# A change to a kernel

A Trainium2 kernel in Tile. Each change is traced through the code before it is run; then its result is given, and at the end why.

## The inputs

From the reference program:

~~~python
D_MODEL = 1024
BATCH = 1
SEQ = 1024
DEPTH = 1
CHUNK = 64
N_MEM = 256
HEAD_DIM = 64
D_MIX = D_MODEL
FOX_HEADS = D_MIX // 2 // HEAD_DIM
CHK_HEADS = D_MIX // 2 // HEAD_DIM
D_FOX = FOX_HEADS * HEAD_DIM
D_CHK = CHK_HEADS * HEAD_DIM
LEFT_CHUNKS = 8
BAND = (LEFT_CHUNKS + 1) * CHUNK
MAX_REL = 128
N_REL = 2 * MAX_REL + 1
Q_BLOCK = 128
MEM_HEADS = 4
MEM_HEAD_DIM = D_MODEL // MEM_HEADS
D_FF = 4 * D_MODEL
EPS = 1e-6
D_IN = 3 * D_FOX + FOX_HEADS + 3 * D_CHK
kernel_name = 'hybrid_fox_chunkrel_memxattn_block'
_drawn_inputs = setup_inputs
def setup_inputs(seed: int = 0) -> dict:
    key = jax.random.key(seed)
    ks = jax.random.split(key, 24)
    f32 = jnp.float32
    def w(k, shape, fan_in):
        return jax.random.normal(k, shape, f32) * fan_in ** -0.5
    def gain(k, n):
        return 1.0 + 0.05 * jax.random.normal(k, (DEPTH, n), f32)
    return {
        'x': jax.random.normal(ks[0], (BATCH, SEQ, D_MODEL), f32),
        'mem': jax.random.normal(ks[1], (BATCH, N_MEM, D_MODEL), f32),
        'w_in': w(ks[2], (DEPTH, D_MODEL, D_IN), D_MODEL),
        'b_fgt': 3.0 + 0.1 * jax.random.normal(ks[3], (DEPTH, FOX_HEADS), f32),
        'rel_bias': 0.2 * jax.random.normal(ks[4], (DEPTH, CHK_HEADS, N_REL), f32),
        'g_fox_out': gain(ks[5], D_FOX),
        'g_chk_out': gain(ks[6], D_CHK),
        'w_out': w(ks[7], (DEPTH, D_MIX, D_MODEL), D_MIX),
        'g_mix_pre': gain(ks[8], D_MODEL),
        'g_mix_post': gain(ks[9], D_MODEL),
        'g_mem_kv': gain(ks[10], D_MODEL),
        'w_mq': w(ks[11], (DEPTH, D_MODEL, D_MODEL), D_MODEL),
        'w_mk': w(ks[12], (DEPTH, D_MODEL, D_MODEL), D_MODEL),
        'w_mv': w(ks[13], (DEPTH, D_MODEL, D_MODEL), D_MODEL),
        'w_mo': w(ks[14], (DEPTH, D_MODEL, D_MODEL), D_MODEL),
        'g_mem_pre': gain(ks[15], D_MODEL),
        'g_mem_post': gain(ks[16], D_MODEL),
        'w_ff1': w(ks[17], (DEPTH, D_MODEL, D_FF), D_MODEL),
        'w_ff2': w(ks[18], (DEPTH, D_FF, D_MODEL), D_FF),
        'g_ff_pre': gain(ks[19], D_MODEL),
        'g_ff_post': gain(ks[20], D_MODEL),
    }
def setup_inputs(seed=0):
    import zlib
    import numpy as np
    out = dict(_drawn_inputs(seed))
    spreads = {}
    factors = {}
    for name, (base, spread) in spreads.items():
        noise = np.random.default_rng([zlib.crc32(name.encode()), seed]).standard_normal(out[name].shape)
        drawn = base * np.exp(spread * noise) if base else spread * noise
        out[name] = __import__('jax').numpy.asarray(drawn.astype(out[name].dtype))
    for name, factor in factors.items():
        out[name] = (out[name] * factor).astype(out[name].dtype)
    return out
~~~

## The kernel

This version passes the check below. Parts that the changes do not touch are left out, as marked.

~~~python
import math
from contextlib import ExitStack
import concourse.bass as bass
import concourse.tile as tile
from concourse import mybir
from concourse.masks import make_identity
F32 = mybir.dt.float32
F32R = mybir.dt.float32r
BF16 = mybir.dt.bfloat16
AF = mybir.ActivationFunctionType
ALU = mybir.AluOpType
PSUM = bass.MemoryType.PSUM
DRAM = bass.MemoryType.DRAM
P = 128
S = 1024
D = 1024
KC = D // P
TB = S // P
# ... lines 19 to 21 left out
EPS = 1e-6
BIG = 1e30
# ... lines 24 to 27 left out
        self.flow, self.free = flow, [0.0] * n
    def ready(self, n=1):
        return len(self.free) >= n and sorted(self.free)[n - 1] <= self.flow.now
    def take(self):
        self.free.sort()
        self.free.pop(0)
    def give(self, at):
        self.free.append(at)
class Flow:
    def __init__(self):
        self.now = self.end = 0.0
        self.free = dict.fromkeys(("V", "S", "G", "D"), 0.0)
# ... lines 40 to 43 left out
    def put(self, eng, at, cost, call, then=None, level=0):
        self.count += 1
        self.waiting[eng].append((level, at, self.count, cost, call, then))
    def load(self, at, call, then=None, took=4.5):
        self.put("D", at, 0.55, call, then and (lambda end: then(end + took)))
    def chain(self, at, parts, then=None, level=2):
# ... lines 50 to 72 left out
        self.now = t
    def run(self, streams, more=lambda: False):
        heads = [[g, next(g, None)] for g in streams]
        idle = 0
        while any(h[1] for h in heads) or more():
            for pump in self.pumps:
                pump()
            for h in heads:
                if h[1] and h[1][1]():
                    cost = h[1][0]
                    self.end = self.now + cost + 0.2
                    h[1] = next(h[0], None)
                    self.upto(self.now + cost)
                    idle = 0
                    break
            else:
                idle += 1
                assert idle < 4000, "no step can be taken"
                self.upto(self.now + 0.05)
        last = self.now
        self.upto(math.inf)
        self.now = last
# ... lines 95 to 99 left out
def build(ctx, tc, nc, out, t):
    def pool(name, bufs=1, space=None, stack=ctx, **kw):
# ... lines 102 to 104 left out
    const = pool("const")
    small = pool("small", 4)
    wp = pool("w")
    up = pool("u4")
    psp = pool("ps", space=PSUM)
    dr = pool("dr", space=DRAM)
    def mm_tile(shape, name, tag="mm"):
        return psp.tile(shape, F32, tag=tag, bufs=2, name=name)
    def u4(name, shape, dt=F32R):
        return up.tile(list(shape), dt, tag="u4", bufs=30, name=name)
# ... lines 115 to 140 left out
    def mm3(ps, lh, ll, rh, rl, start, stop, more=False):
        nc.tensor.matmul(ps, lh, rh, start=start, stop=False, skip_group_check=more)
        nc.tensor.matmul(ps, lh, rl, start=False, stop=False, skip_group_check=more)
        nc.tensor.matmul(ps, ll, rh, start=False, stop=stop, skip_group_check=more)
# ... lines 145 to 149 left out
        nc.gpsimd.tensor_scalar(r, ss, EPS, None, op0=ALU.add)
# ... lines 151 to 156 left out
    def to_T(xa, xb, act, c0, name, tags=("tr", "tr")):
# ... lines 158 to 166 left out
        for k in range(0, KC, 2):
# ... lines 168 to 170 left out
            src = trs[k // 2].rearrange("p a q b -> p a (q b)")
            i, o = k // act.per, k % act.per
            dh = act.h[i][:, o:o + 2, c0:c0 + 256]
            nc.scalar.activation(dh, src, AF.Copy)
# ... lines 175 to 188 stand in the diff
    nc.vector.memset(o512, 1.0 / 512.0)
    ones = const.tile([1, P], F32, name="ones")
    nc.vector.memset(ones, 1.0)
    bfgt = const.tile([8, 1], F32, name="bfgt")
    gcol = const.tile([P, KC], F32, name="gcol")
    od = [[dr.tile([P, HT], F32, name=f"od{k}_{h}") for h in range(2)] for k in range(KC)]
    x1d = [dr.tile([P, D], F32, name=f"x1d{b}") for b in range(TB)]
    x2d = [dr.tile([P, D], F32, name=f"x2d{b}") for b in range(TB)]
# ... lines 197 to 212 left out
        junk = p1.tile([P, D], BF16, tag="ph", bufs=2, name=f"junk{b}")
# ... lines 214 to 218 left out
            rows.extend(p1.tile([8, 768], F32, tag="sp", bufs=5, name=k) for k in ("rrow", "rsrc"))
# ... lines 220 to 246 left out
        ps = mm_tile([P, n], f"v{g}_{kb}")
# ... lines 248 to 255 left out
    ORDER = (("c", 0), ("c", 1), ("f", 0), ("f", 1), ("f", 2), ("f", 3), ("c", 2), ("c", 3))
    HALVES = [(slice(a * 64, a * 64 + 64), slice(64 - a * 64, 128 - a * 64)) for a in range(2)]
    flow = Flow()
    free = {k: Tokens(flow, n) for k, n in
            dict(s=2, tr=2, pv=2, mm=2, sp=1, p=2, klo=4, bias=2, raw=2, w=0, u4=6,
                 q=4, mp=4, pt=1, xt=2, wq=0).items()}
    seen = {}
    def there(*keys):
        return all(flow.past(seen.get(k, math.inf)) for k in keys)
    def mark(key):
        return lambda at: seen.__setitem__(key, at)
# ... lines 267 to 271 left out
    class Stock:
        def __init__(self):
# ... lines 274 to 284 left out
            self.blocks += [(("mk", nb), t["w_mk"][nb], [P, KC, P]) for nb in range(KC)]
            self.blocks += [(("mv", nh, kp), row_pair(t["w_mv"], kp, nh), [P, 2, HT])
                            for nh in range(2) for kp in range(4)]
            pair = [P, 2, HT]
            self.blocks += [(("wo", g, nh, i), row_pair(t["w_out"], 2 * g + i, nh), pair)
                            for g in range(2) for nh in range(2) for i in range(2)]
            for th in range(2):
                self.blocks += [(("mq", th, h, nb), t["w_mq"][h * 2 + nb], [P, KC, P])
                                for h in range(4) for nb in range(2)]
# ... lines 294 to 299 stand in the diff
                    if b[0][:3] == ("mo", 1, 1):
                        self.home[b[0]] = "u4"
                    elif b[0][:2] != ("mo", 1):
                        self.home[b[0]] = ("w", "w", "wq")[turn % 3]
# ... lines 304 to 306 left out
        def load(self, n=1):
            for _ in range(n):
                key, src, shape = self.to_load.pop(0)
                raw = wp.tile(shape, F32, tag="wraw", bufs=3, name="wraw" + "_".join(map(str, key)))
                nc.sync.dma_start(raw, src)
                self.raw[key] = raw
                self.to_split.append(key)
        def hi(self, key):
            raw, nm = self.raw[key], "_".join(map(str, key))
            home, shape = self.home.get(key, "w"), list(raw.shape)
# ... lines 317 to 324 left out
        def lo(self, key, eng, half=None):
# ... lines 326 to 339 left out
        def done(self, key):
            home = self.home.get(key, "w")
            for _ in range(1 + (home == "u4")):
                free[home].give(flow.end)
        def pump(self):
            while self.to_load:
# ... lines 346 to 357 left out
                self.load()
                flow.put("D", flow.now, 0.55, lambda: None, lambda at, k=key: seen.__setitem__(("raw", k), at + 4.2))
            while self.to_split and there(("raw", self.to_split[0])):
                key = self.to_split[0]
                home = self.home.get(key, "w")
                n = 1 + (home == "u4")
                if not free[home].ready(n):
                    break
# ... lines 366 to 372 stand in the diff
                    last = lambda end: (seen.__setitem__(key, end), free["raw"].give(end))
                    if eng == "V":
                        flow.put(eng, at, 1.22, lambda: self.lo(key, e), last, 1)
                    else:
                        flow.put(eng, at, 1.3, lambda: self.lo(key, e, 0), lambda end: flow.put(
                            eng, end, 1.3, lambda: self.lo(key, e, 1), last, 2), 2)
                flow.put("S", flow.now, 1.06, lambda key=key: self.hi(key), halves, 2)
    def forget_gates():
        z, e, l, u = [p1.tile([8, S], F32, tag="sp", bufs=5, name=f"f{n}") for n in "zelu"]
        parts = []
        for g in range(2):
            tr = mm_tile([8, 4, P], f"ftr{g}", "tr")
            for j in range(4):
                nc.tensor.transpose(tr[:, j, :], fcol[:, g * 4 + j, :], ident)
            parts.append(("V", 0.75, lambda g=g, tr=tr: nc.vector.tensor_scalar(
                z[:, g * HT:(g + 1) * HT], tr.rearrange("p a b -> p (a b)"), bfgt, None, op0=ALU.add)))
        parts += [
            ("V", 0.7, lambda: nc.vector.tensor_scalar(l, z, -1.0, None, op0=ALU.mult)),
            ("V", 1.2, lambda: nc.vector.tensor_tensor(l, l, z, op=ALU.min)),
            ("S", 1.1, lambda: nc.scalar.activation(e, l, AF.Exp)),
            ("V", 0.7, lambda: nc.vector.tensor_scalar(u, e, 1.0, None, op0=ALU.add)),
            ("S", 2.4, lambda: nc.scalar.activation(l, u, AF.Ln)),
            ("V", 1.3, lambda: nc.vector.scalar_tensor_tensor(e, u, 1.0, e, op0=ALU.subtract, op1=ALU.subtract)),
            ("S", 2.4, lambda: nc.scalar.activation(u, l, AF.Exp, scale=-1.0)),
            ("V", 1.2, lambda: nc.vector.tensor_tensor(e, e, u, op=ALU.mult)),
            ("V", 1.2, lambda: nc.vector.tensor_sub(e, e, l)),
            ("V", 1.3, lambda: nc.vector.scalar_tensor_tensor(e, z, 0.0, e, op0=ALU.min, op1=ALU.add)),
            ("V", 0.9, lambda: nc.vector.memset(u, 0.0)),
            ("V", 2.3, lambda: nc.vector.tensor_tensor_scan(l, e, u, 0.0, op0=ALU.add, op1=ALU.add)),
            ("D", 0.55, lambda: nc.sync.dma_start(cd, l))]
        def done(at):
            seen["gates"] = at
            for _ in range(4):
                free["sp"].give(at)
        for _ in range(2):
            free["tr"].take()
        flow.chain(flow.end, parts[:2], lambda at: [free["tr"].give(at) for _ in range(2)] and
# ... lines 410 to 416 stand in the diff
        def pump(self):
            while self.left and free["bias"].ready():
                n, a = self.left[0]
                kind, pr = ORDER[n]
                if kind == "f" and not there("gates"):
                    break
                self.left.pop(0)
                free["bias"].take()
                h = pr * 2 + a
                def load(n=n, a=a, kind=kind, h=h):
                    bt = bias[n, a] = p1.tile([P, S], F32, tag="bias", bufs=2, name=f"bias{kind}{h}")
                    if kind == "f":
                        nc.sync.dma_start(bt, cd[h:h + 1, :].to_broadcast([P, S]))
                    else:
                        row = rd[h:h + 1, :]
                        nc.sync.dma_start(bt[:, 0:640], bass.AP(tensor=row.tensor, offset=row.offset,
                                                                ap=[[1, P], [1, 640]]))
                def edges(bt):
# ... lines 435 to 453 stand in the diff
                    k0, boff = b0 * P, 0 if kind == "f" else 640 - nk
# ... lines 455 to 465 stand in the diff
                        if fresh and not j:
                            free["sp"].take()
                            tile_ = p1.tile([P, S], F32, tag="sp", bufs=5, name=f"sp{nm}")
                        sp = tile_ if g > 1 else tile_[:, q * HT:(q + 1) * HT]
# ... lines 470 to 477 stand in the diff
                                out=sp[:, o:o + w], in0=ps[:, :w], in1=bt[:, boff + o:boff + o + w],
                                scale=1.0, scalar=3e38 if j == 0 else mn[:, 0:1],
                                op0=ALU.add, op1=ALU.min, accum_out=mn[:, j:j + 1])
                        if not last:
                            flow.put("V", flow.end, 0.15 + w / 950, reduce, free["s"].give)
                        else:
                            sm = small.tile([P, 2], F32, tag="sm", bufs=6, name=f"sm{nm}")
                            exp = lambda sp=sp[:, :nk], m=mn[:, j:j + 1], sm=sm: nc.scalar.activation(
                                sp, sp, AF.Exp, scale=-1.0, bias=m, accum_out=sm[:, 0:1])
                            inv = lambda sm=sm: nc.vector.reciprocal(sm[:, 1:2], sm[:, 0:1])
# ... lines 488 to 504 stand in the diff
        kbs = list(range(lo[0], 2 * g + 2))
        out = []
        for c in range(0, len(kbs), 2):
            slots = [(j, q) for j in range(2) for q in range(2)]
            outside = lambda: [m for m, (j, q) in enumerate(slots) if not lo[q] <= kbs[c + j] <= 2 * g + q]
            if outside():
                slots = slots[2:] + slots[:2]
            out.append((kbs[c:c + 2], slots, outside()))
        return out
    def turn_steps():
        for n, a, g in units:
            for c, (kbs, slots, dead) in enumerate(key_steps(n, g)):
                yield (0.109 * (4 - len(dead)),
                       lambda: there(("p", n, a, g, 0), ("p", n, a, g, 1)) and free["tr"].ready() and free["p"].ready())
                free["tr"].take()
                free["p"].take()
                nm = f"{n}{a}{g}{c}"
                live = slice(1 if dead == [0] else 0, 3 if dead == [3] else 4)
                tr = mm_tile([P, 4, P], f"ptr{nm}", "tr")
                ph = p1.tile([P, 4, P], F32R, tag="ph", bufs=2, name=f"ph{nm}")
                pl = p1.tile([P, 4, P], F32R, tag="pl", bufs=2, name=f"pl{nm}")
                for m, (j, q) in enumerate(slots):
                    if m in dead:
                        def zero(ph=ph, pl=pl, m=m):
                            nc.gpsimd.memset(f(ph[:, m, :]), 0.0)
                            nc.gpsimd.memset(f(pl[:, m, :]), 0.0)
                        flow.put("G", flow.now, 0.45, zero)
                    else:
                        sp, b0, i = probs[n, a, g][q]
                        k = kbs[j] - b0
                        nc.tensor.transpose(tr[:, m, :], sp[:, k * P:(k + 1) * P], ident)
                def split(at, ph=ph, pl=pl, tr=tr, live=live, key=("t", n, a, g, c)):
                    def done(end):
                        seen[key] = end
                        free["tr"].give(end)
                    flow.put("V", at, 0.7, lambda: nc.vector.tensor_sub(pl[:, live, :], tr[:, live, :],
                                                                        f(ph[:, live, :])), done)
                flow.put("S", flow.end, 0.6, lambda ph=ph, tr=tr, live=live: nc.scalar.activation(
                    ph[:, live, :], tr[:, live, :], AF.Copy), split)
                trs[n, a, g, c] = ph, pl
            for _ in range(1 + (g > 1)):
                free["sp"].give(flow.end)
    def value_steps():
        landed = [all_of(("od", k), 32) for k in range(2)]
        for n, a, g in units:
            kind, pr = ORDER[n]
# ... lines 551 to 554 left out
            for c, (kbs, slots, dead) in enumerate(steps):
                yield (0.48, lambda: there(("t", n, a, g, c), ("v", n, 0), ("v", n, 1))
                       and (c or free["pv"].ready()))
                if c == 0:
                    free["pv"].take()
                    pv = mm_tile([P, 2, P], f"pv{n}{a}{g}", "pv")
                ph, pl = trs.pop((n, a, g, c))
                for half in range(2):
# ... lines 563 to 569 left out
                    nc.tensor.matmul(pv, v, pl[:, hs, :], start=False, stop=c + 1 == len(steps) and half == 1)
                free["p"].give(flow.end)
            def leave(pv=pv, kind=kind, nm=f"{n}{a}{g}", own=own, oth=oth, kcol=kcol, g=g, step=1 if kind == "f" else -1):
                ot = p1.tile([P, 2, P], F32, tag="ot", bufs=2, name=f"ot{nm}")
                o2 = p1.tile([P, 2, P], F32, tag="o2", bufs=2, name=f"o2{nm}")
                flow.put("S", flow.end, 0.4, lambda: nc.scalar.activation(o2[own], pv[oth], AF.Copy), lambda at: flow.put(
                    "V", at, 0.43, lambda: nc.vector.tensor_add(ot[own, :, ::step], pv[own], o2[own]),
                    lambda end: (free["pv"].give(end), flow.load(end, lambda: nc.sync.dma_start(
# ... lines 578 to 584 stand in the diff
        count = [m, 0.0]
        def one(at):
            count[0] -= 1
            count[1] = max(count[1], at)
            if count[0] == 0:
                seen[key] = count[1]
                if then:
                    then(count[1])
        return one
    def project_steps(what, n, part):
        kind, pr = ORDER[n]
        u = 3 if what == "v" else 2
        for th in range(2):
# ... lines 598 to 627 left out
            for a, (own, oth) in enumerate(HALVES):
                def last(at, both=both):
# ... lines 630 to 632 left out
                if what == "q":
                    pv = ps.rearrange("p (a b) -> p a b", b=P)[:, :, ::1 if kind == "f" else -1]
# ... lines 635 to 659 left out
                tr = mm_tile([P, 4, P], f"vtr{n}{th}", "tr")
# ... lines 661 to 665 left out
                    flow.put("V", at, 0.7, lambda: nc.vector.tensor_sub(
                        dst[:, :, :, 64:128], src, f(dst[:, :, :, 0:64])),
                        lambda end: (free["tr"].give(end), seen.__setitem__(key, end)), 1)
# ... lines 669 to 679 left out
            tr = mm_tile([P, 2, 2, P], f"tr_mem{k}", "tr")
# ... lines 681 to 687 left out
                flow.put("V", at, 0.7, lambda: nc.vector.tensor_sub(dl, src, f(dh)),
                         lambda end: (free["tr"].give(end), seen.__setitem__(("mT", k), end)), 1)
# ... lines 690 to 700 left out
                junk = p1.tile([P, D], BF16, tag="ph", bufs=2, name=f"junkm{b}")
                nc.scalar.activation(junk, xt, AF.Square, scale=1.0 / 32.0, accum_out=ss)
            def root(r=r, ss=ss):
                nc.gpsimd.tensor_scalar(r, ss, EPS, None, op0=ALU.add)
                nc.gpsimd.tensor_tensor(r, r, mhalf[:, 0:1], op=ALU.pow)
# ... lines 706 to 716 left out
    def memory_steps(keep):
        for nb in range(KC):
# ... lines 719 to 733 left out
            flow.put("S", flow.end, 0.4, lambda nb=nb, ps=ps: nc.scalar.activation(km.hi(nb), ps, AF.Copy),
                     lambda at, nb=nb, ps=ps: flow.put("V", at, 0.43, lambda: nc.vector.tensor_sub(
                         km.lo(nb), ps, f(km.hi(nb))), free["mm"].give, 1), 1)
        vh, vl = [], []
        for nh, bank in enumerate(("mm", "s")):
# ... lines 739 to 759 left out
                                 lambda at, m=m, p=ps[m], cs=cs, bank=bank: flow.put("V", at, 0.7, lambda: nc.vector.tensor_sub(
                                     vl[m][:, cs], p, f(vh[m][:, cs])), free[bank].give, 1), 1)
# ... lines 762 to 764 left out
        keep += [km, vh, vl]
    gains, ys, h2, h3, xin, outs, qm, pm, pt = {}, {}, {}, {}, {}, {}, {}, {}, {}
    parts = {}
    class Outputs:
        def __init__(self):
            self.left = [(th, g) for g in range(2) for th in range(2)]
# ... lines 771 to 777 stand in the diff
                    free["u4"].take()
                self.one(th, g)
        def one(self, th, g):
            yh = [u4(f"yT_hi{th}{g}{i}", (P, 2, HT)) for i in range(2)]
            yl = [u4(f"yT_lo{th}{g}{i}", (P, 2, HT)) for i in range(2)]
            sq = u4(f"sq{th}{g}", (P, HT), F32)
            os = [u4(f"oin{th}{g}{i}", (P, 2, HT), F32) for i in range(2)]
            parts[th, g] = yh, yl, sq
            split = all_of(("y", th, g), 4)
            def summed(at):
                adds = [lambda o=o: nc.vector.tensor_add(sq, sq, o) for o in
                        (os[0][:, 1, :], os[1][:, 0, :], os[1][:, 1, :])]
                def done(end):
                    seen["sq", th, g] = end
                    for _ in range(2):
                        free["u4"].give(end)
                flow.chain(at, [("V", 0.7, call) for call in adds], done, 1)
            squared = all_of(("squares", th, g), 4, summed)
            for i in range(2):
                for j in range(2):
                    kc = g * 4 + i * 2 + j
                    gc, o, dh, dl = gcol[:, kc:kc + 1], os[i][:, j, :], yh[i][:, j, :], yl[i][:, j, :]
                    dst = sq if kc % 4 == 0 else o
                    def loaded(at, gc=gc, o=o, dh=dh, dl=dl, dst=dst):
                        flow.chain(at, [
                            ("S", 0.63, lambda: nc.scalar.activation(dh, o, AF.Copy, scale=gc)),
                            ("V", 0.75, lambda: nc.vector.scalar_tensor_tensor(
                                dl, o, gc, f(dh), op0=ALU.mult, op1=ALU.subtract))],
                            lambda end: (split(end), flow.put("S", end, 0.63, lambda: nc.scalar.activation(
# ... lines 807 to 829 stand in the diff
    def inverse_rms(a, name, b=None):
        r = small.tile([P, 1], F32, tag="rstd", bufs=8, name=name)
        if b is None:
            nc.gpsimd.tensor_scalar(r, a, EPS, None, op0=ALU.add)
        else:
            nc.gpsimd.tensor_scalar(r, a, b, EPS, op0=ALU.add, op1=ALU.add)
        nc.gpsimd.tensor_tensor(r, r, mhalf[:, 0:1], op=ALU.pow)
        return r
    def y_tiles(nm, th):
        for _ in range(4):
            free["u4"].take()
        ys[nm, th] = ([u4(f"y{nm}{th}{b}", (P, D), F32) for b in range(4)],
                      [small.tile([P, 2], F32, tag="ssy", bufs=8, name=f"ss{nm}{th}{b}") for b in range(4)])
    class Rows:
        def __init__(self):
            self.left = [("w", n) for n in range(TB)] + [("m", n) for n in range(4)]
        def pump(self):
            while self.left and free["xt"].ready():
# ... lines 848 to 852 left out
                def load(nm=nm, n=n):
                    xin[nm, n] = p2.tile([P, D], F32, tag="xt", bufs=2, name=f"xt{nm}{n}")
                    nc.sync.dma_start(xin[nm, n], t["x"][n * P:(n + 1) * P, :] if nm == "w" else x1d[n])
                flow.load(flow.now, load, mark(("xt", nm, n)))
    def close_row(nm, n, at, dst, gnext, then):
# ... lines 858 to 860 left out
        def root(k, a, b=None):
            r[k] = inverse_rms(a, f"r{nm}{n}{k}", b)
        def add():
            x = xin[nm, n]
            nc.vector.scalar_tensor_tensor(x, y, r[0], x, op0=ALU.mult, op1=ALU.add)
        def store(end):
            flow.load(end, lambda: nc.sync.dma_start(dst[n], xin[nm, n]), mark(("x1d", n)) if nm == "w" else None, 3)
            rest = [("S", 1.1, lambda: square_sum(xin[nm, n], s2)),
                    ("G", 0.95, lambda: root(1, s2)),
                    ("V", 1.3, lambda: nc.vector.scalar_tensor_tensor(y, xin[nm, n], r[1], gains[gnext],
                                                                      op0=ALU.mult, op1=ALU.mult))]
            flow.chain(end, rest, lambda t_: (free["xt"].give(t_), then(t_)), 1)
        def wait(end):
            if ("xt", nm, n) in seen:
                flow.put("V", max(end, seen["xt", nm, n]), 1.3, add, store, 1)
# ... lines 876 to 884 stand in the diff
                for k in range(4):
                    yield (0.681, lambda: k % 2 or there(("wo", g, nh, k // 2)) and (k or
                           there(("y", th, g), ("rs", th, g)) and free["mm"].ready()
                           and (("w", th) in ys or free["u4"].ready(4))))
                    if k == 0:
                        free["mm"].take()
                        ps = mm_tile([P, HT], f"yw{th}{g}{nh}{b}")
                        if ("w", th) not in ys:
                            y_tiles("w", th)
                        yh, yl, sq = parts[th, g]
# ... lines 895 to 902 left out
                else:
                    def out(yc=yc, ps=ps, r=r):
                        nc.vector.scalar_tensor_tensor(yc, ps, r, yc, op0=ALU.mult, op1=ALU.add)
                    def rest(at, yc=yc, ssc=ssc, cs=cs, n=th * 4 + b, nh=nh):
                        free["mm"].give(at)
                        parts_ = [("S", 0.65, lambda: square_sum(yc, ssc, HT)),
# ... lines 909 to 919 stand in the diff
    def mixed(n):
        def then(at):
            seen["h2", n] = at
            if n == TB - 1:
                for key, src in (("memo", "g_mem_post"), ("ff", "g_ff_pre")):
                    flow.load(at, lambda key=key, src=src: gains.__setitem__(key, gain(p2, t[src], src)), mark(key))
# ... lines 926 to 937 left out
                tr = mm_tile([P, 2, 2, P], f"tr_{name}{th}{a}{k}", "tr")
# ... lines 939 to 946 left out
                    flow.put("V", at, 0.7, lambda: nc.vector.tensor_sub(dl, src, f(dh)),
                             lambda end: (free["tr"].give(end), seen.__setitem__(key, end)))
# ... lines 949 to 971 left out
                             "V", at, 0.7, lambda: nc.vector.scalar_tensor_tensor(
                                 b, ps, 0.0625, f(a), op0=ALU.mult, op1=ALU.subtract),
# ... lines 974 to 976 left out
    def memory_score_steps():
        for th in range(2):
            for h in range(4):
                for b in range(4):
                    yield (0.72, lambda: there(("qm", th, h, 0), ("qm", th, h, 1)) and free["s"].ready()
                           and free["mp"].ready())
                    free["s"].take()
                    free["mp"].take()
                    bs = slice(b * P, (b + 1) * P)
                    ps = mm_tile([P, NM], f"ms{th}{h}{b}", "s")
                    for nb in range(2):
                        qh, ql = qm[th, h, nb]
                        mm3(ps, qh[:, bs], ql[:, bs], km.hi(h * 2 + nb), km.lo(h * 2 + nb), nb == 0, nb == 1)
                    st = small.tile([P, 3], F32, tag="mst", bufs=4, name=f"mst{th}{h}{b}")
                    pr = pm[th, h, b] = p2x.tile([P, NM], F32, tag="mp", bufs=4, name=f"mp{th}{h}{b}")
                    top = lambda st=st, ps=ps: nc.vector.tensor_reduce(
                        st[:, 0:1], ps, axis=mybir.AxisListType.X, op=ALU.max, negate=True)
                    exp = lambda st=st, ps=ps, pr=pr: nc.scalar.activation(
                        pr, ps, AF.Exp, bias=st[:, 0:1], accum_out=st[:, 1:2])
                    inv = lambda st=st: nc.vector.reciprocal(st[:, 2:3], st[:, 1:2])
                    mul = lambda st=st, pr=pr: nc.gpsimd.tensor_scalar(
                        pr, pr, st[:, 2:3], 1.0, op0=ALU.mult, op1=ALU.mult)
                    flow.chain(flow.end, [("V", 0.43, top), ("S", 0.5, exp)],
                               lambda at, inv=inv, mul=mul, key=("pm", th, h, b): (
                                   free["s"].give(at),
                                   flow.chain(at, [("V", 0.17, inv), ("G", 0.5, mul)], mark(key), 0)), 0)
                for _ in range(2):
                    free["q"].give(flow.end)
    def memory_turn_steps():
        for th in range(2):
            for h in range(4):
                for b2 in range(2):
                    yield 0.436, lambda: there(*(("pm", th, h, b2 * 2 + j) for j in range(2))) \
                        and free["tr"].ready() and (b2 or free["pt"].ready())
                    if b2 == 0:
                        free["pt"].take()
                        pt[th, h] = [p2x.tile([P, 2, HT], F32R, tag=k, bufs=1, name=f"{k}{th}{h}") for k in ("ph2", "pl2")]
                    free["tr"].take()
                    tr = mm_tile([P, 2, 2, P], f"mtr{th}{h}{b2}", "tr")
                    for j in range(2):
                        for m in range(2):
                            nc.tensor.transpose(tr[:, m, j, :], pm[th, h, b2 * 2 + j][:, m * P:(m + 1) * P], ident)
                        free["mp"].give(flow.end)
                    dh, dl = (x[:, :, b2 * 256:(b2 + 1) * 256].rearrange("p m (j q) -> p m j q", q=P) for x in pt[th, h])
                    flow.put("S", flow.end, 0.6, lambda dh=dh, tr=tr: nc.scalar.activation(dh, tr, AF.Copy),
                             lambda at, dh=dh, dl=dl, tr=tr, key=("pt", th, h, b2): flow.put(
                                 "V", at, 0.7, lambda: nc.vector.tensor_sub(dl, tr, f(dh)),
                                 lambda end: (free["tr"].give(end), seen.__setitem__(key, end))))
    def memory_out_steps():
        for th in range(2):
            for h in range(4):
                done = all_of(("o", th, h), 2)
                for nb in range(2):
                    yield 1.362, lambda: there(("pt", th, h, 0), ("pt", th, h, 1)) and free["pv"].ready() \
                        and (nb or free["u4"].ready(2))
                    if nb == 0:
                        for _ in range(2):
                            free["u4"].take()
                        outs[th, h] = u4(f"oT_hi{th}{h}", (P, 2, HT)), u4(f"oT_lo{th}{h}", (P, 2, HT))
                    free["pv"].take()
                    ps = mm_tile([P, HT], f"mo{th}{h}{nb}", "pv")
                    c0 = h * 256 + nb * P
                    ph, pl = pt[th, h]
                    for m in range(2):
                        mm3(ps, vmh[m][:, c0:c0 + P], vml[m][:, c0:c0 + P], ph[:, m, :], pl[:, m, :], m == 0, m == 1)
                    oh, ol = (x[:, nb, :] for x in outs[th, h])
                    flow.put("S", flow.end, 0.6, lambda oh=oh, ps=ps: nc.scalar.activation(oh, ps, AF.Copy),
                             lambda at, oh=oh, ol=ol, ps=ps, done=done: flow.put(
                                 "V", at, 0.7, lambda: nc.vector.tensor_sub(ol, ps, f(oh)),
                                 lambda end: (free["pv"].give(end), done(end))))
                free["pt"].give(flow.end)
        for _ in range(8):
            free["u4"].give(flow.end)
    def product_steps(th, nhs):
        for nh in nhs:
# ... lines 1052 to 1054 left out
            for kp, b in first + [(kp, b) for kp in (2, 3) for b in range(4)]:
# ... lines 1056 to 1070 left out
                if kp == 3:
                    y, ss = (x[b] for x in ys["m", th])
                    both = []
                    def left(at, both=both, tag=tag, n=th * 4 + b, nh=nh):
                        both.append(at)
                        if len(both) == 2:
                            free[tag].give(at)
                            if nh == 1:
                                close_row("m", n, at, x2d, "ff", mark(("h3", n)))
                    flow.put("V", flow.end, 0.7, lambda y=y, p=ps[b], cs=cs: nc.vector.tensor_tensor(
                        y[:, cs], p, gains["memo"][:, cs], op=ALU.mult), left)
                    flow.put("S", flow.end, 0.65, lambda p=ps[b], ss=ss, nh=nh: square_sum(p, ss[:, nh:nh + 1], HT), left)
        if th == 0:
# ... lines 1084 to 1091 stand in the diff
        yield from product_steps(1, (0,))
    def second_rows():
        yield from row_steps("w", 0, "h2", "h2T")
        yield from row_steps("w", 1, "h2", "h2T")
        yield from row_steps("m", 0, "h3", "h3T")
    def filler_steps(keep):
        for n in range(8):
            part = all_of(("qk", n), 12)
            yield from project_steps("q", n, part)
            if n > 3:
                yield from project_steps("v", n, part)
# ... lines 1103 to 1109 stand in the diff
        for n in range(4):
            for th in range(2):
# ... lines 1112 to 1118 stand in the diff
        grow = p1.tile([1, D], F32, tag="bias", bufs=2, name="grow")
        nc.sync.dma_start(grow, t["g_mix_pre"])
        xs = [load_x(0), load_x(1)]
        raw1 = value_weights(1)
        xs += [load_x(2), load_x(3)]
        vs = {g: value_tiles(g) for g in (1, 0)}
        gpre = p1.tile([P, D], F32, tag="bias", bufs=2, name="gpre")
        for i in range(2):
            ps = mm_tile([P, HT], f"gpre{i}", "pv")
# ... lines 1128 to 1171 left out
    p2xs = ExitStack()
    p2x = pool("p2x", stack=p2xs)
    with tc.manual_schedule():
        free["wq"].give(flow.now)
# ... lines 1176 to 1182 stand in the diff
    o = [outs[1, h] for h in range(4)]
    y, ss = ys["m", 1]
    h3 = [acts["h3", 0]]
    NP = FF // (2 * P)
# ... lines 1187 to 1227 left out
    def product(ps, w, off, blk, more=False):
# ... lines 1229 to 1237 left out
    def put(j, i, c):
        nc.sync.dma_start(gd[i][j // 2][:, j % 2, :], c)
# ... lines 1240 to 1257 left out
        _, p1, g11, add = first_row(j, was.pop(j), ("mm", "s"))
# ... lines 1259 to 1271 left out
    wo = [stock.w["mo", 1, 1, kp] for kp in range(4)]
# ... lines 1273 to 1281 left out
                tr = mm_tile([P, 2, 2, P], f"trx{a}{kp}", ("tr", "pv")[self.i])
# ... lines 1283 to 1339 left out
        ps = mm_tile([P, HT], f"ym11{b}", "tr" if b < 2 else "pv")
        for kp in range(4):
# ... lines 1342 to 1351 left out
    units = [Turn(a, i) for a in range(2) for i in range(2)]
    add = {}
# ... lines 1354 to 1356 left out
    add[0] = ahead(0)
# ... lines 1358 to 1363 left out
    add[1] = ahead(1)
# ... lines 1365 to 1371 left out
    add[2] = ahead(2)
# ... lines 1373 to 1382 left out
        def load(self, k, apart=False):
            if apart:
                self.raw[k] = u4(f"wfu{self.j}", (P, D), F32)
                nc.sync.dma_start(self.raw[k], t["w_ff1"][self.j + k * NP].rearrange("p a b -> p (a b)"))
            else:
                self.raw[k] = ff1_raw(self.j + k * NP)
# ... lines 1389 to 1399 left out
        def split(self, n):
            raw, width, p, tag = self.src[n]
            if p is pws:
                q = self.j % 2
                self.w[n] = HiLo(raw, width, pws[q], f"{tag}{q}", 1, f"{n}{self.j}").both(nc.vector)
            else:
                self.w[n] = HiLo(raw, width, p, tag, 2, f"{n}{self.j}").both(nc.vector)
# ... lines 1407 to 1410 left out
    add[3] = ahead(3)
# ... lines 1412 to 1416 left out
    add[4] = ahead(4)
# ... lines 1418 to 1429 left out
    add[5] = ahead(5)
# ... lines 1431 to 1433 left out
    add[6] = ahead(6)
# ... lines 1435 to 1447 left out
    order = ((0, "B11"), (1, "B21"), (4, "T2"), (3, "T1"), (5, "T3"), (6, "B22"), (2, "T4"))
# ... lines 1449 to 1575 left out
        def squares(b, nh, apart=False):
# ... lines 1577 to 1726 left out
~~~

## The check

Each version is built for the chip and then run in the instruction-level simulator with its race detector on. The run must end, and the outputs must be finite and agree with the reference within bounds. A version can fail by a data race, a semaphore race, a deadlock, NaN or inf, wrong values, a read of memory that it has not written, or a refusal by the build. The simulator fills memory that was never written with NaN and refuses most reads of bytes that still belong to an earlier tile. Tile gives a tile its slot at its first write; tiles of one tag take their slots in the order in which the code first writes them, while other ready work may be reordered; a deadlock over slots is found when the kernel is built. The race detector takes semaphore waits and drains, with what follows from them, as order. Queue order serves between TensorE's matmuls and transposes, except in the row-tile case below; on another engine it does not order a compute instruction's write after an earlier compute instruction's read, whatever the distance. It also counts as data races, when nothing orders them, two engines on one PSUM bank and 32-partition quadrant, reads included; two matmuls from different row tiles of one tiling mode into one bank and quadrant; and two Pool instructions in which different Q7 cores both read or both write the same 16 partitions, the cores being counted from each operand's start partition. A wait on an engine's compute instruction covers its earlier compute instructions. Most reads of SBUF or PSUM bytes last written under another tensor's name are refused, padding included.

## Change 1, to the kernel above

~~~diff
--- before.py
+++ after.py
@@ -175,14 +175,6 @@
             nc.vector.tensor_sub(act.l[i][:, o:o + 2, c0:c0 + 256], src, f(dh))
     ident = const.tile([P, P], F32, name="ident")
     make_identity(nc, ident)
-    identb = const.tile([P, P], BF16, name="identb")
-    nc.vector.tensor_copy(identb, ident)
-    maskf = up.tile([P, P], F32, tag="u4", bufs=30, name="maskf")
-    nc.vector.memset(maskf, 0.0)
-    nc.gpsimd.affine_select(out=maskf, in_=maskf, compare_op=ALU.is_ge, fill=BIG,
-                            base=0, pattern=[[-1, P]], channel_multiplier=1)
-    mask = const.tile([P, P], BF16, name="mask")
-    nc.vector.tensor_copy(mask, maskf)
     mhalf = const.tile([P, 4], F32, name="mhalf")
     nc.vector.memset(mhalf, -0.5)
     o512 = const.tile([P, 1], F32, name="o512")
@@ -294,6 +286,8 @@
                 self.blocks += [(("mo", th, nh, kp), row_pair(t["w_mo"], kp, nh), pair)
                                 for nh in range(2) for kp in range(4)]
             self.home = {("wo", 0, 1, 0): "wq", ("wo", 0, 1, 1): "u4", ("wo", 1, 1, 0): "wq", ("wo", 1, 1, 1): "u4"}
+            self.home.update({("mk", nb): "u4" for nb in range(1, KC, 2)})
+            self.home.update({("mv", nh, kp): "u4" for nh in range(2) for kp in (1, 3)})
             turn = 0
             for b in self.blocks:
                 if b[0][0] in ("mq", "mo"):
@@ -366,7 +360,7 @@
                 for _ in range(n):
                     free[home].take()
                 self.to_split.pop(0)
-                vec = key[0] not in "qkv"
+                vec = key[0] not in "qkv" and (key[0] != "mk" or key[1] % 2)
                 self.turned += 1
                 def halves(at, key=key, eng="V" if vec else "G"):
                     e = nc.vector if eng == "V" else nc.gpsimd
@@ -410,7 +404,8 @@
                    flow.chain(at, parts[2:], done))
     bias, qs, kd, kl, vs2, probs, trs, pvs = {}, {}, {}, {}, {}, {}, {}, {}
     heads = [(n, a) for n in range(8) for a in range(2)]
-    units = [(n, a, g) for n, a in heads for g in range(4)]
+    groups = lambda n: (3, 2, 1, 0) if ORDER[n][0] == "f" else range(4)
+    units = [(n, a, g) for n, a in heads for g in groups(n)]
     class Biases:
         def __init__(self):
             self.left = list(heads)
@@ -435,19 +430,30 @@
                     nc.gpsimd.memset(bt[0:64, 0:64], BIG)
                     nc.gpsimd.memset(bt[64:128, 576:640], BIG)
                 if kind == "f":
-                    flow.load(flow.now, load, mark(("bias", n, a)))
+                    flow.load(flow.now, load, lambda at, n=n, a=a: (mark(("bias", n, a))(at), mask_block(n, a, TB - 1, at)))
                 else:
                     flow.load(flow.now, load, lambda at, n=n, a=a: flow.put(
                         "G", at, 0.3, lambda: edges(bias[n, a]), mark(("bias", n, a))))
     def block_range(kind, i):
         return 0 if kind == "f" else max(0, i - 4)
+    masked = {}
+    def mask_block(n, a, i, at):
+        bt = bias[n, a][:, i * P:(i + 1) * P]
+        flow.put("G", at, 0.5, lambda: nc.gpsimd.affine_select(
+            out=bt, in_=bt, compare_op=ALU.is_ge, fill=BIG, base=0, pattern=[[-1, P]], channel_multiplier=1),
+            lambda end: masked[n, a, i](end))
     def score_steps():
+        ready = {}
+        for n, a in heads:
+            for i in range(TB):
+                masked[n, a, i] = all_of(("masked", n, a, i), 2, lambda at, key=(n, a, i): ready[key](at))
         for n, a in heads:
             kind, pr = ORDER[n]
             h = pr * 2 + a
-            for g in range(4):
-                probs[n, a, g] = []
-                for q, i in enumerate((2 * g, 2 * g + 1)):
+            for g in groups(n):
+                probs[n, a, g] = {}
+                for q in (1, 0) if kind == "f" else (0, 1):
+                    i = 2 * g + q
                     nm = f"{kind}{h}g{g}{i}"
                     b0 = block_range(kind, i)
                     nk = (i + 1 - b0) * P
@@ -455,11 +461,11 @@
                     first = nk if nk <= 512 else 512 if nk - 512 >= 256 else nk - 256
                     pieces = [(0, first), (first, nk - first)] if nk > first else [(0, nk)]
                     mn = small.tile([P, 2], F32, tag="mn", bufs=6, name=f"mn{nm}")
-                    fresh = g > 1 or q == 0
+                    fresh = g > 1 or not probs[n, a, g]
                     for j, (o, w) in enumerate(pieces):
                         wide = max(w, 256)
                         last = j == len(pieces) - 1
-                        yield (2 * (wide / 2400 + 0.0135) + 0.08 * (kind == "f" and last),
+                        yield (2 * (wide / 2400 + 0.0135),
                                lambda: there(("qk", n), ("bias", n, a)) and free["s"].ready()
                                and (not fresh or j or free["sp"].ready()))
                         free["s"].take()
@@ -470,8 +476,6 @@
                         ps = mm_tile([P, HT], f"s{nm}{j}", "s")
                         qb = qs[n, a][:, i * P:(i + 1) * P]
                         nc.tensor.matmul(ps[:, :wide], qb, kd[n, a][:, k0 + o:k0 + o + wide], start=True, stop=False)
-                        if kind == "f" and last:
-                            nc.tensor.matmul(ps[:, w - P:w], identb, mask, start=False, stop=False)
                         nc.tensor.matmul(ps[:, :wide], qb, kl[n, a][:, k0 + o:k0 + o + wide], start=False, stop=True)
                         def reduce(o=o, w=w, j=j, ps=ps, sp=sp, mn=mn, bt=bias[n, a], boff=boff):
                             nc.vector.tensor_tensor_reduce(
@@ -488,17 +492,25 @@
                             mul = lambda sp=sp[:, :nk], sm=sm: nc.gpsimd.tensor_scalar(
                                 sp, sp, sm[:, 1:2], 1.0, op0=ALU.mult, op1=ALU.mult)
                             rest = [("S", 0.25 + nk / 1090, exp), ("V", 0.17, inv), ("G", 0.25 + nk / 1150, mul)]
-                            end_of_head = g == 3 and q == 1
-                            def after(at, rest=rest, key=("p", n, a, g, q), end_of_head=end_of_head):
+                            end_of_head = i == (0 if kind == "f" else TB - 1)
+                            def after(at, rest=rest, key=("p", n, a, g, q), end_of_head=end_of_head, kind=kind, i=i):
                                 free["s"].give(at)
+                                if kind == "f" and i:
+                                    mask_block(*key[1:3], i - 1, at)
                                 if end_of_head:
                                     free["bias"].give(at)
                                 flow.chain(at, rest, mark(key), 0)
-                            flow.put("V", flow.end, 0.15 + w / 950, reduce, after)
-                            probs[n, a, g].append((sp, b0, i))
+                            go = lambda at, w=w, reduce=reduce, after=after: flow.put("V", at, 0.15 + w / 950, reduce, after)
+                            if kind == "f":
+                                ready[n, a, i] = go
+                                masked[n, a, i](flow.end)
+                            else:
+                                go(flow.end)
+                            probs[n, a, g][q] = sp, b0, i
             for what, m in (("u4", 2), ("klo", 1)):
                 for _ in range(m):
                     free[what].give(flow.end)
+        seen["scored"] = flow.end
     def key_steps(n, g):
         kind = ORDER[n][0]
         lo = [block_range(kind, i) for i in (2 * g, 2 * g + 1)]
@@ -578,7 +590,7 @@
                         od[kcol][g // 2][own, (g % 2) * 256:(g % 2) * 256 + 256],
                         ot[own].rearrange("p a b -> p (a b)")), landed["fc".index(kind)], 2.2))))
             leave()
-            if g == 3 and a == 1:
+            if g == groups(n)[3] and a == 1:
                 for _ in range({1: 4, 3: 4}.get(n, 2 if n > 3 else 0)):
                     free["u4"].give(flow.end)
     def all_of(key, m, then=None):
@@ -771,7 +783,7 @@
         def pump(self):
             while self.left:
                 th, g = self.left[0]
-                if not (there(("od", g), "projected") and free["u4"].ready(7) and (g == 0 or ("w", 1) in ys)):
+                if not (there(("od", g), "scored") and free["u4"].ready(7) and (g == 0 or ("w", 1) in ys)):
                     break
                 self.left.pop(0)
                 for _ in range(7):
@@ -807,23 +819,22 @@
                                 dst, o, AF.Square), squared, 1)), 1)
                     flow.load(flow.now, lambda o=o, kc=kc: nc.sync.dma_start(o, od[kc][th]), loaded, 7.0 - 3 * g)
     outputs = Outputs()
-    def rstd_steps():
-        for g in range(2):
-            for th in range(2):
-                yield 0.5, lambda: there(("sq", th, g)) and free["pv"].ready()
-                free["pv"].take()
-                sq = parts[th, g][2]
-                rs = parts["rs", th, g] = small.tile([P, 4], F32, tag="rs4", bufs=4, name=f"rs{th}{g}")
-                ps = mm_tile([P, 4], f"ssh{th}{g}", "pv")
-                for b in range(4):
-                    nc.tensor.matmul(ps[:, b:b + 1], sq[:, b * P:(b + 1) * P], o512, start=True, stop=True)
-                free["u4"].give(flow.end)
-                def add(rs=rs, ps=ps):
-                    nc.vector.tensor_scalar(rs, ps, EPS, None, op0=ALU.add)
-                def root(at, rs=rs, key=("rs", th, g)):
-                    free["pv"].give(at)
-                    flow.put("G", at, 1.1, lambda: nc.gpsimd.tensor_tensor(rs, rs, mhalf[:, 0:4], op=ALU.pow), mark(key))
-                flow.put("V", flow.end, 0.16, add, root)
+    def rstd_steps(g):
+        for th in range(2):
+            yield 0.5, lambda: there(("sq", th, g)) and free["pv"].ready()
+            free["pv"].take()
+            sq = parts[th, g][2]
+            rs = parts["rs", th, g] = small.tile([P, 4], F32, tag="rs4", bufs=4, name=f"rs{th}{g}")
+            ps = mm_tile([P, 4], f"ssh{th}{g}", "pv")
+            for b in range(4):
+                nc.tensor.matmul(ps[:, b:b + 1], sq[:, b * P:(b + 1) * P], o512, start=True, stop=True)
+            free["u4"].give(flow.end)
+            def add(rs=rs, ps=ps):
+                nc.vector.tensor_scalar(rs, ps, EPS, None, op0=ALU.add)
+            def root(at, rs=rs, key=("rs", th, g)):
+                free["pv"].give(at)
+                flow.put("G", at, 1.1, lambda: nc.gpsimd.tensor_tensor(rs, rs, mhalf[:, 0:4], op=ALU.pow), mark(key))
+            flow.put("V", flow.end, 0.16, add, root)
     def square_sum(x, ss, n=1024):
         junk = p2.tile([P, D], BF16, tag="junk", bufs=1, name="junk")
         nc.scalar.activation(junk[:, :n], x, AF.Square, scale=1.0 / 32.0, accum_out=ss)
@@ -876,9 +887,8 @@
             else:
                 flow.put("G", end + 0.5, 0.0, lambda: None, wait)
         flow.put("G", at, 0.95, lambda: root(0, ss[:, 0:1], ss[:, 1:2]), wait, 1)
-    def mix_steps(g, order):
-        for nh, th in order:
-            yh, yl, sq = parts[th, g] if (th, g) in parts else (None,) * 3
+    def mix_steps(g):
+        for th, nh in ((0, 0), (0, 1), (1, 0), (1, 1)):
             cs = slice(nh * HT, (nh + 1) * HT)
             for b in range(4):
                 c = slice(b * P, (b + 1) * P)
@@ -909,11 +919,9 @@
                                   ("V", 0.7, lambda: nc.vector.tensor_tensor(yc, yc, gains["mix"][:, cs], op=ALU.mult))]
                         flow.chain(at, parts_, (lambda end: close_row("w", n, end, x1d, "mem", mixed(n))) if nh else None, 1)
                     flow.put("V", flow.end, 0.7, out, rest)
-            if (nh, th) == order[-1] or order[order.index((nh, th)) + 1][0] != nh or g:
-                last = g == 0 or th == 1
-                if last:
-                    for k in range(2):
-                        stock.done(("wo", g, nh, k))
+            if th == 1:
+                for k in range(2):
+                    stock.done(("wo", g, nh, k))
             if nh == 1:
                 for _ in range(4):
                     free["u4"].give(flow.end)
@@ -1084,8 +1092,8 @@
             for _ in range(8):
                 free["u4"].give(flow.end)
     def second_filler():
-        yield from mix_steps(0, ((0, 0), (0, 1), (1, 0), (1, 1)))
-        yield from mix_steps(1, ((0, 0), (1, 0), (0, 1), (1, 1)))
+        yield from mix_steps(0)
+        yield from mix_steps(1)
         yield from query_steps(0)
         yield from product_steps(0, (0, 1))
         yield from query_steps(1)
@@ -1103,7 +1111,6 @@
             yield from project_steps("k", n, part)
         for _ in range(16):
             free["u4"].give(flow.end)
-        seen["projected"] = flow.end
         yield from memory_steps(keep)
     def attention_phase():
         keep = []
@@ -1112,7 +1119,8 @@
                 seen["v", n, th] = 0.0
         biases = Biases()
         flow.pumps += [stock.pump, biases.pump, outputs.pump]
-        flow.run([value_steps(), turn_steps(), score_steps(), side_steps(), filler_steps(keep)])
+        flow.run([value_steps(), turn_steps(), score_steps(), side_steps(), rstd_steps(0),
+                  filler_steps(keep)])
         return keep
     stock = Stock()
     with tc.manual_schedule():
@@ -1176,7 +1184,7 @@
         for key, src in (("mix", "g_mix_post"), ("mem", "g_mem_pre")):
             gains[key] = gain(p2, t[src], src)
         flow.pumps[1] = Rows().pump
-        flow.run([memory_out_steps(), memory_turn_steps(), memory_score_steps(), rstd_steps(), second_rows(),
+        flow.run([memory_out_steps(), memory_turn_steps(), memory_score_steps(), rstd_steps(1), second_rows(),
                   second_filler()], lambda: stock.to_load or stock.to_split)
     p2xs.close()
     gmpost, gffpre = gains["memo"], gains["ff"]
~~~

### Trace

1. The diff, hunk by hunk.
- a. `identb`, `maskf` (one "u4" slot) and `mask` are removed.
- b. Odd "mk" blocks and "mv" blocks with kp 1, 3 get home "u4".
- c. `vec` is false for even "mk" blocks, so their low half moves to GpSimd.
- d. `groups(n)` runs 3,2,1,0 for "f" heads; `units` follows.
- e. `mask_block` writes BIG in place into `bias[n, a][:, i*P:(i+1)*P]`; `masked`, `ready` gate the last reduce.
- f. q order is (1, 0) for "f"; `probs` becomes a dict; `fresh` is redefined.
- g. The mask matmul leaves the "s" PSUM group.
- h. `end_of_head`, `after`, `go`; new `seen["scored"]`.
- i. `value_steps` gives "u4" tokens at `groups(n)[3]`.
- j. `Outputs.pump` waits for "scored" in place of "projected".
- k. `rstd_steps(g)`; g=0 runs in the attention phase, tags "pv", "rs4".
- l. `mix_steps(g)` has one fixed order; `stock.done` at `th == 1`.

2. Mask values (e, g). The old pattern gave value p − j, kept where p ≥ j, BIG elsewhere, added to `ps[:, w-P:w]`. The new call has the same arguments on the bias block i. For "f", `boff` is 0 and b0 is 0, so key block i sits at bias columns i·128 to (i+1)·128. The reduce forms `ps + bt` with op1 min, so BIG arrives in the same sum, and `exp` with `scale=-1.0, bias=m` gives 0. The operand is an fp32 SBUF tile on the instruction that already served `maskf`.

3. Does the in-place mask damage other query blocks? Block i reads columns 0 to (i+1)·128. The order is i = 7,6,…,0 (g=3: q=1,0; g=0: i=1,0). Block 7 is masked after the load, in the load's callback. Block i−1 is masked in `after` of block i, which runs after the last reduce of i is emitted. Is piece j=0 of block i emitted before that? For i=7, nk=1024, pieces (0,512),(512,512); block 6 lies in the second. For i=4, nk=640, pieces (0,384),(384,256); block 3 (384–512) is again in the last piece. For i=5, nk=768, pieces (0,512),(512,256), block 4 is in the last. The diagonal block i always lies in the last piece, and piece 0 of block i−1 never holds block i−1 when two pieces exist. So every needed unmasked read precedes the mask in program order, and Tile adds the V-read to G-write wait on the tile.

4. Emission order of the two reduces. The j=1 reduce takes `scalar=mn[:, 0:1]` from j=0. The j=0 reduce is put at its `flow.end`; the j=1 `go` fires at the later of the mask end and a later `flow.end`. Both are level 0 on "V", with j=0 holding the smaller `at`. The picking code (lines 50–72) is left out; the printed tuple `(level, at, count…)` puts j=0 first.

5. `masked` counts. Each key needs 2 calls. i=7: one from the load's `mask_block`, one from the score step. i=6…0: one from `after` of i+1 (`if kind == "f" and i`), one from the score step. `ready[key]` is set on the line before `masked[n, a, i](flow.end)`, so it exists at the second call. The dictionary is filled before the first `yield`, reached by `next(g, None)` at the start of `run`, before any pump. The names `n, a` in `after` come from `key[1:3]`, bound early.

6. Can "s" tokens (2 banks) lock? Last piece of 7 holds one; piece 0 of 6 takes the other and returns it without a gate; last piece of 6 waits for mask 6, which needs only the last reduce of 7, which needs mask 7 from the load. For i ≤ 3 single pieces: 3 and 2 hold both banks, 3 reduces after mask 3, which came from block 4. The chain always advances, and `free["bias"]` returns at i=0, the final reader.

7. "sp" tiles (f). For g>1 each q is fresh, two tiles, and `1 + (g > 1)` tokens return. For g=1, "f": q=1 finds `probs` empty, takes a tile, uses columns 512–1024 (nk=512); q=0 finds it filled and uses 0–512 (nk=384). One tile, one token returned. First-write order within the tag: piece 0 of block 6 may write its new tile while block 7's tile was already written by its own piece 0, so order holds. For g=1→0, i=1 waits behind i=2 through the mask chain. Demand at the start of an "f" head is 2 tokens for g=3 then 2 for g=2 from 5; `turn_steps` walks `units` in the same order and returns them.

8. PSUM group (g). Two matmuls remain, `start=True` on `kd` and `stop=True` on `kl`, same columns. The removed matmul read only `identb` and `mask`, which are removed too.

9. "u4" accounting (a, b, i, j). Removing `maskf` frees one early use of the 30 slots. A "u4" home takes `n = 2` tokens in `pump` and `done` returns `1 + (home == "u4")`. The `hi` body and the `stock.done` calls of `memory_steps` are left out; the "u4" home already exists for "wo" blocks with [P,2,HT] fp32 = 4 KiB, and [P,KC,P] is also 4 KiB. `project_steps` returns 16 tokens before `memory_steps` consumes these blocks. Could `Outputs` take 7 tokens and starve the stock? It now waits for "scored", when all score tokens are back, and g=1 still needs `("w", 1) in ys`. The budget from here rests on the token counts, which cannot be summed from the printed lines.

10. Hunk c. For "mk", `key[1] % 2` picks V for odd, G for even; `"mk" not in "qkv"` is true. The G path is the halved `lo` used for q, k, v blocks of SBUF operands; shape handling in `lo` is left out.

11. `rstd_steps(0)` in phase one. `run` ends only when this stream ends, so ("sq", th, 0) must arrive: it needs ("od", 0), "scored" and 7 "u4" tokens twice, with 3 returned after the first. ("od", 0) is the "f" kind, landed after heads 2–5. `outputs.pump` is among the pumps. It shares "pv" tokens with `value_steps`; it holds a bank only from four matmuls to `add`, then `root` gives it. `o512`, `mhalf` are const tiles and `small` is an outer pool.

12. `mix_steps` (l). For g=0 the old order was nh-major; now th=0 runs nh 0 and 1 first, so all four ("wo", 0, nh, k) blocks live together until th=1. Homes: (0,0,·) "w" twice, (0,1,0) "wq", (0,1,1) "u4". The g=1 pass had exactly this order and home pattern, and one "wq" token is given at phase start. ("wo", 1, 1, 0) gets "wq" after `done` at th=1, nh=1 of g=0. The y tiles return earlier for th=0; `y_tiles("w", 1)` needs 4 tokens, available after th=0's 4 return. The removed `parts` line is repeated at `k == 0`.

13. Weighing. No fault follows from the printed lines. The riskiest new access is the in-place `affine_select` on the bias tile, closed by `mask_block(*key[1:3], i - 1, at)` inside `after` and the `masked` gate with descending order. The remaining risk is a slot deadlock on "u4" at build, possible but not shown. The forecast is a pass.

Verdict before the run: it passes the check (chance of passing: 66 in 100).

### Result

The version read memory that it had not written, or went out of bounds.

~~~text
RuntimeError: Attempt to read data for sbuf tensor ph3022_3289 (id: 492) accessed memory that's potentially conflicting with
  - ph3020_3226 (line 536, 
~~~

## Trying a fix

The message, cut after "line 536, ", refuses a read of `ph3022_3289` whose bytes still belong to `ph3020_3226`. The name is `f"ph{nm}"`: head n=3, a=0, g=2, step c=2, and tag "ph" has 2 slots, so c=2 follows c=0. That step has kbs 4, 5; block 5 lies beyond query block 4, so `dead` is [0] and only the memset `zero` fills slot 0. Yet `("t", n, a, g, c)` is set by the V subtraction over `live` alone, so `value_steps` can emit its matmuls before `zero` leaves "G". The added `mask_block` calls on "G" likely set it off by delaying `zero`. A repair can make the key wait for every writer; counting them keeps the changed work where it is.

~~~diff
--- before.py
+++ after.py
@@ -533,4 +533,5 @@
                 nm = f"{n}{a}{g}{c}"
                 live = slice(1 if dead == [0] else 0, 3 if dead == [3] else 4)
+                written = all_of(("t", n, a, g, c), 1 + len(dead))
                 tr = mm_tile([P, 4, P], f"ptr{nm}", "tr")
                 ph = p1.tile([P, 4, P], F32R, tag="ph", bufs=2, name=f"ph{nm}")
@@ -541,12 +542,12 @@
                             nc.gpsimd.memset(f(ph[:, m, :]), 0.0)
                             nc.gpsimd.memset(f(pl[:, m, :]), 0.0)
-                        flow.put("G", flow.now, 0.45, zero)
+                        flow.put("G", flow.now, 0.45, zero, written)
                     else:
                         sp, b0, i = probs[n, a, g][q]
                         k = kbs[j] - b0
                         nc.tensor.transpose(tr[:, m, :], sp[:, k * P:(k + 1) * P], ident)
-                def split(at, ph=ph, pl=pl, tr=tr, live=live, key=("t", n, a, g, c)):
+                def split(at, ph=ph, pl=pl, tr=tr, live=live, written=written):
                     def done(end):
-                        seen[key] = end
+                        written(end)
                         free["tr"].give(end)
                     flow.put("V", at, 0.7, lambda: nc.vector.tensor_sub(pl[:, live, :], tr[:, live, :],
~~~

The key now appears only after the subtraction and each memset have been emitted, so the matmuls of a step with a dead slot follow both writers of `ph` and `pl` in program order. The count is 1 plus `len(dead)`, one call per writer, and `zero` waits on nothing that the value step supplies, so no cycle arises. Later value steps may shift the emission order; a "u4" deadlock or another missing gate could still have been hidden, which is the main remaining doubt. Chance of passing: 77 in 100.

The patched version passed the check.

The pass confirms that the gate cures the fault for the rest of the change, which is kept whole. That `mask_block` delayed `zero` stays the try's guess: the picker's lines are left out and that hunk was not run alone. The patched version was not run on a chip. The patch orders only what `value_steps` reads; it gives up emitting those matmuls ahead of a late memset. The try's "one call per writer" is loose: the Copy into `ph` has no call of its own and is covered because `split` follows it. Another write is counted by no gate either: for rows of two pieces, the last reduce and `exp` read what the first reduce wrote and follow it only by the order in which the left-out picker lines take calls on "V".

## Why change 1 failed

The rule comes from the code: `Flow` fixes program order, and Tile orders a read only after writes traced before it. The refusal of another tile's bytes is the simulator's. In the passing kernel these lines were protected only by modelled timing: `zero` came out before the `pv` matmuls, which wait out the Copy and the subtraction (0.6 + 0.7). By the code a chip would be harmed too: stale probabilities would weight key block 5 (not run).

The trace in hindsight. No step visited `zero` in `turn_steps`. Step 7 touched that function only for tokens: "`turn_steps` walks `units` in the same order and returns them". Steps 3 to 6 traced `mask_block` for its own data, and step 10 took up the even "mk" halves on GpSimd, but neither asked which other "G" work could be pushed later. Step 13, "No fault follows from the printed lines", is false in that the uncounted memset is printed; it left unasked whether untouched calls keep their emission order.

The printed code showed the gap: a call on "G" without `then`, and a gate in `value_steps` that counted one writer of two. Which unit loses depends on the picker, which is left out, so the reading yields a strong risk, not the tile name.

The piece arithmetic and mask order of steps 3 to 7 recount correctly. The feared "u4" deadlock did not occur; the patched version keeps those hunks. Step 9 misnames one giver, with no effect on the verdict: the loop that returns 16 "u4" tokens stands in `filler_steps`, not in `project_steps`.

To carry over. When a change adds or reorders work on one queue of a hand-written emission scheduler, list every other call on that queue whose completion no reader's gate counts, whether it has no callback or one that only returns a token, and check that each reader's gate counts all writers of the tile, memsets of dead slots included.
